# Final RMS norm statistics: splitting the last sum of squares between GPSIMD and VectorE, and moving its TensorE reduction earlier

A Trainium2 kernel in raw Bass, reviewed for correctness before it was run.

## The reference

~~~python
import math
import jax, jax.numpy as jnp
from jax import lax
import numpy as np
D_MODEL = 1024
BATCH = 1
SEQ = 512
DEPTH = 2
MEM_LEN = 256
D_FF = 2816
CONV_CH = 256
CONV_W = 31
SC_CH = 256
SC_W = 3
N_HEADS = 8
HEAD_DIM = 64
ATT_W = N_HEADS * HEAD_DIM
IDX_HEADS = 4
IDX_DIM = 64
TOPK_MAX = 256
Q_BLOCK = 128
ROPE_THETA = 10000.0
XA_HEADS = 4
XA_DIM = D_MODEL // XA_HEADS
MIX_W = CONV_CH + SC_CH + ATT_W
SPLIT_SIZES = (CONV_CH, CONV_CH,
               SC_CH, SC_CH, SC_CH,
               ATT_W, ATT_W, ATT_W,
               IDX_HEADS * IDX_DIM, IDX_DIM, IDX_HEADS)
N_IN = sum(SPLIT_SIZES)
SPLIT_POINTS = tuple(int(v) for v in np.cumsum(SPLIT_SIZES)[:-1])
IDX_SCALE = (IDX_HEADS ** -0.5) * (IDX_DIM ** -0.5)
def rms_norm(x, g, eps=1e-6):
    xf = x.astype(jnp.float32)
    y = xf * lax.rsqrt(jnp.mean(xf * xf, axis=-1, keepdims=True) + eps)
    return (y * g.astype(jnp.float32)).astype(x.dtype)
def layer_norm(x, g, b, eps=1e-5):
    xf = x.astype(jnp.float32)
    mu = jnp.mean(xf, axis=-1, keepdims=True)
    var = jnp.mean(jnp.square(xf - mu), axis=-1, keepdims=True)
    y = (xf - mu) * lax.rsqrt(var + eps)
    return (y * g.astype(jnp.float32) + b.astype(jnp.float32)).astype(x.dtype)
def swiglu(h, w_gate, w_up, w_down):
    return (jax.nn.silu(h @ w_gate) * (h @ w_up)) @ w_down
def causal_dwconv(x, w):
    width, ch = w.shape
    return lax.conv_general_dilated(
        x, w[:, None, :].astype(x.dtype), window_strides=(1,), padding=[(width - 1, 0)],
        dimension_numbers=('NWC', 'WIO', 'NWC'), feature_group_count=ch)
def rope_tables(positions, dim):
    inv_freq = ROPE_THETA ** (-jnp.arange(0, dim, 2, dtype=jnp.float32) / dim)
    ang = positions.astype(jnp.float32)[..., None] * inv_freq
    return jnp.cos(ang), jnp.sin(ang)
def apply_rope(t, cos, sin):
    tf = t.astype(jnp.float32)
    half = tf.shape[-1] // 2
    t1, t2 = tf[..., :half], tf[..., half:]
    c, s = cos[:, :, None, :], sin[:, :, None, :]
    return jnp.concatenate([t1 * c - t2 * s, t2 * c + t1 * s], axis=-1).astype(t.dtype)
def conformer_conv(a_val, a_gate, dw, dw_b, ln_g, ln_b):
    h = a_val * jax.nn.sigmoid(a_gate)
    h = causal_dwconv(h, dw) + dw_b
    return jax.nn.silu(layer_norm(h, ln_g, ln_b))
def short_gated_conv(b_gate, c_gate, h, w):
    return b_gate * causal_dwconv(c_gate * h, w)
def dsa_attention(q, k, v, q_idx, k_idx, w_idx):
    bsz, seq, nh, dh = q.shape
    topk = min(TOPK_MAX, seq // 4)
    nb = seq // Q_BLOCK
    key_pos = jnp.arange(seq)
    b_ar = jnp.arange(bsz)[:, None, None]
    def to_blocks(t):
        return jnp.moveaxis(t.reshape(bsz, nb, Q_BLOCK, *t.shape[2:]), 1, 0)
    q_pos = jnp.arange(seq).reshape(nb, Q_BLOCK)
    def one_block(args):
        qb, qib, wb, tb = args
        logits = jnp.einsum('bqhd,bsd->bqhs', qib, k_idx).astype(jnp.float32)
        score = jnp.einsum('bqh,bqhs->bqs', wb.astype(jnp.float32), jax.nn.relu(logits)) * IDX_SCALE
        causal = key_pos[None, :] <= tb[:, None]
        score = jnp.where(causal[None], score, -jnp.inf)
        top_val, top_idx = lax.top_k(score, topk)
        k_sel = k[b_ar, top_idx]
        v_sel = v[b_ar, top_idx]
        s = jnp.einsum('bqhd,bqkhd->bqhk', qb, k_sel).astype(jnp.float32) * (dh ** -0.5)
        s = jnp.where(jnp.isfinite(top_val)[:, :, None, :], s, -jnp.inf)
        p = jax.nn.softmax(s, axis=-1).astype(v.dtype)
        return jnp.einsum('bqhk,bqkhd->bqhd', p, v_sel)
    out = lax.map(one_block, (to_blocks(q), to_blocks(q_idx), to_blocks(w_idx), q_pos))
    return jnp.moveaxis(out, 0, 1).reshape(bsz, seq, nh * dh)
def memory_cross_attention(h, mem_n, wq, wkv, wo):
    bsz, seq, _ = h.shape
    m = mem_n.shape[1]
    q = (h @ wq).reshape(bsz, seq, XA_HEADS, XA_DIM)
    k, v = jnp.split(mem_n @ wkv, 2, axis=-1)
    k = k.reshape(bsz, m, XA_HEADS, XA_DIM)
    v = v.reshape(bsz, m, XA_HEADS, XA_DIM)
    s = jnp.einsum('bshd,bmhd->bhsm', q, k).astype(jnp.float32) * (XA_DIM ** -0.5)
    p = jax.nn.softmax(s, axis=-1).astype(v.dtype)
    o = jnp.einsum('bhsm,bmhd->bshd', p, v).reshape(bsz, seq, D_MODEL)
    return o @ wo
def first_inputs(seed: int = 0) -> dict:
    key = jax.random.key(seed)
    ks = iter(jax.random.split(key, 32))
    L, D, F = DEPTH, D_MODEL, D_FF
    def w(shape, fan_in):
        return jax.random.normal(next(ks), shape, jnp.float32) * (fan_in ** -0.5)
    def gain(shape):
        return 1.0 + 0.01 * jax.random.normal(next(ks), shape, jnp.float32)
    def bias(shape):
        return 0.01 * jax.random.normal(next(ks), shape, jnp.float32)
    x = jax.random.normal(next(ks), (BATCH, SEQ, D), jnp.float32)
    mem = jax.random.normal(next(ks), (BATCH, MEM_LEN, D), jnp.float32)
    start = jax.random.randint(next(ks), (BATCH, 1), 0, 1024, dtype=jnp.int32)
    positions = (start + jnp.arange(SEQ, dtype=jnp.int32)[None, :]).astype(jnp.int32)
    return {
        "x": x, "mem": mem, "positions": positions,
        "ffn1_norm": gain((L, D)), "ffn1_w_gate": w((L, D, F), D), "ffn1_w_up": w((L, D, F), D),
        "ffn1_w_down": w((L, F, D), F),
        "mix_norm": gain((L, D)), "w_in": w((L, D, N_IN), D),
        "conf_dw": w((L, CONV_W, CONV_CH), CONV_W), "conf_dw_b": bias((L, CONV_CH)),
        "conf_ln_g": gain((L, CONV_CH)), "conf_ln_b": bias((L, CONV_CH)),
        "sc_dw": w((L, SC_W, SC_CH), SC_W),
        "w_out": w((L, MIX_W, D), MIX_W),
        "xa_norm": gain((L, D)), "mem_norm": gain((L, D)),
        "xa_wq": w((L, D, D), D), "xa_wkv": w((L, D, 2 * D), D), "xa_wo": w((L, D, D), D),
        "ffn2_norm": gain((L, D)), "ffn2_w_gate": w((L, D, F), D), "ffn2_w_up": w((L, D, F), D),
        "ffn2_w_down": w((L, F, D), F),
        "final_norm": gain((D,)),
    }
def first_block(x, mem, positions, ffn1_norm, ffn1_w_gate, ffn1_w_up, ffn1_w_down, mix_norm, w_in,
              conf_dw, conf_dw_b, conf_ln_g, conf_ln_b, sc_dw, w_out, xa_norm, mem_norm,
              xa_wq, xa_wkv, xa_wo, ffn2_norm, ffn2_w_gate, ffn2_w_up, ffn2_w_down, final_norm):
    bsz, seq, _ = x.shape
    cos, sin = rope_tables(positions, HEAD_DIM)
    for l in range(DEPTH):
        x = x + 0.5 * swiglu(rms_norm(x, ffn1_norm[l]), ffn1_w_gate[l], ffn1_w_up[l], ffn1_w_down[l])
        h = rms_norm(x, mix_norm[l])
        (a_val, a_gate, b_gate, c_gate, b_h, q, k, v,
         q_idx, k_idx, w_idx) = jnp.split(h @ w_in[l], SPLIT_POINTS, axis=-1)
        y_a = conformer_conv(a_val, a_gate, conf_dw[l], conf_dw_b[l], conf_ln_g[l], conf_ln_b[l])
        y_b = short_gated_conv(b_gate, c_gate, b_h, sc_dw[l])
        q = apply_rope(q.reshape(bsz, seq, N_HEADS, HEAD_DIM), cos, sin)
        k = apply_rope(k.reshape(bsz, seq, N_HEADS, HEAD_DIM), cos, sin)
        v = v.reshape(bsz, seq, N_HEADS, HEAD_DIM)
        q_idx = apply_rope(q_idx.reshape(bsz, seq, IDX_HEADS, IDX_DIM), cos, sin)
        k_idx = apply_rope(k_idx[:, :, None, :], cos, sin)[:, :, 0, :]
        y_c = dsa_attention(q, k, v, q_idx, k_idx, w_idx)
        x = x + jnp.concatenate([y_a, y_b, y_c], axis=-1) @ w_out[l]
        x = x + memory_cross_attention(rms_norm(x, xa_norm[l]), rms_norm(mem, mem_norm[l]),
                                       xa_wq[l], xa_wkv[l], xa_wo[l])
        x = x + 0.5 * swiglu(rms_norm(x, ffn2_norm[l]), ffn2_w_gate[l], ffn2_w_up[l], ffn2_w_down[l])
    return rms_norm(x, final_norm)
RET_HEADS = 4
RET_QK_DIM = 64
RET_V_DIM = 128
RET_CHUNK = 128
DIFF_HEADS = 4
DIFF_HEAD_DIM = 64
DIFF_V_DIM = 2 * DIFF_HEAD_DIM
FFN_HIDDEN = ((int(math.ceil(8 * D_MODEL / 3)) + 255) // 256) * 256
NORM_EPS = 1e-6
RET_Q_W = RET_HEADS * RET_QK_DIM
RET_V_W = RET_HEADS * RET_V_DIM
DIFF_QK_W = DIFF_HEADS * 2 * DIFF_HEAD_DIM
DIFF_V_W = DIFF_HEADS * DIFF_V_DIM
IN_SPLITS = [RET_Q_W, RET_Q_W, RET_V_W, RET_V_W, DIFF_QK_W, DIFF_QK_W, DIFF_V_W]
IN_WIDTH = sum(IN_SPLITS)
MIX_WIDTH = RET_V_W + DIFF_V_W
def rmsnorm(x, g):
    xf = x.astype(jnp.float32)
    y = xf * lax.rsqrt(jnp.mean(xf * xf, axis=-1, keepdims=True) + NORM_EPS)
    return (y * g.astype(jnp.float32)).astype(x.dtype)
def retention_gammas():
    return 1.0 - jnp.exp2(-5.0 - jnp.arange(RET_HEADS, dtype=jnp.float32))
def retention_chunkwise(q, k, v):
    B, S, H, dk = q.shape
    dv = v.shape[-1]
    C = RET_CHUNK
    N = S // C
    dt = q.dtype
    log_g = jnp.log(retention_gammas())
    k = k * jnp.asarray(dk ** -0.5, dt)
    q = q.reshape(B, N, C, H, dk)
    k = k.reshape(B, N, C, H, dk)
    v = v.reshape(B, N, C, H, dv)
    idx = jnp.arange(C, dtype=jnp.float32)
    rel = idx[:, None] - idx[None, :]
    decay = jnp.where(rel[None] >= 0,
                      jnp.exp(jnp.maximum(rel, 0.0)[None] * log_g[:, None, None]),
                      0.0).astype(dt)
    s = jnp.einsum('bnchd,bnshd->bnhcs', q, k) * decay
    inner = jnp.einsum('bnhcs,bnshe->bnche', s, v)
    k_decay = jnp.exp((C - 1 - idx)[:, None] * log_g[None, :]).astype(dt)
    kv = jnp.einsum('bnshd,bnshe->nbhde', k * k_decay[:, :, None], v)
    g_chunk = jnp.exp(C * log_g).astype(dt)[None, :, None, None]
    def step(state, kv_n):
        return g_chunk * state + kv_n, state
    _, states = lax.scan(step, jnp.zeros((B, H, dk, dv), dt), kv)
    q_decay = jnp.exp((idx + 1.0)[:, None] * log_g[None, :]).astype(dt)
    cross = jnp.einsum('bnchd,nbhde->bnche', q * q_decay[:, :, None], states)
    return (inner + cross).reshape(B, S, H, dv)
def alibi_slopes(n):
    return jnp.exp2(-8.0 * jnp.arange(1, n + 1, dtype=jnp.float32) / n)
def diff_attention(q, k, v, lam):
    S = q.shape[1]
    d = q.shape[-1]
    scale = d ** -0.5
    slopes = alibi_slopes(q.shape[2])
    outs = []
    for i in range(S // Q_BLOCK):
        q0 = i * Q_BLOCK
        kend = q0 + Q_BLOCK
        qb = q[:, q0:kend]
        kb = k[:, :kend]
        vb = v[:, :kend]
        s = jnp.einsum('bqhjd,bkhjd->bhjqk', qb, kb).astype(jnp.float32) * scale
        dist = (q0 + jnp.arange(Q_BLOCK, dtype=jnp.float32))[:, None] - jnp.arange(kend, dtype=jnp.float32)[None, :]
        s = s - slopes[None, :, None, None, None] * dist
        s = jnp.where(dist >= 0, s, -jnp.inf)
        p = jax.nn.softmax(s, axis=-1)
        a = p[:, :, 0] - lam * p[:, :, 1]
        outs.append(jnp.einsum('bhqk,bkhe->bqhe', a.astype(vb.dtype), vb))
    return jnp.concatenate(outs, axis=1)
def second_inputs(seed: int = 0) -> dict:
    key = jax.random.key(seed)
    ks = jax.random.split(key, 16)
    f = jnp.float32
    def nrm(k, shape, scale):
        return jax.random.normal(k, shape, f) * scale
    def gain(k, shape):
        return 1.0 + 0.02 * jax.random.normal(k, shape, f)
    return {
        "x": jax.random.normal(ks[0], (BATCH, SEQ, D_MODEL), f),
        "attn_norm": gain(ks[1], (DEPTH, D_MODEL)),
        "w_in": nrm(ks[2], (DEPTH, D_MODEL, IN_WIDTH), D_MODEL ** -0.5),
        "ret_norm": gain(ks[3], (DEPTH, RET_V_DIM)),
        "lambda_q1": nrm(ks[4], (DEPTH, DIFF_HEAD_DIM), 0.1),
        "lambda_k1": nrm(ks[5], (DEPTH, DIFF_HEAD_DIM), 0.1),
        "lambda_q2": nrm(ks[6], (DEPTH, DIFF_HEAD_DIM), 0.1),
        "lambda_k2": nrm(ks[7], (DEPTH, DIFF_HEAD_DIM), 0.1),
        "diff_norm": gain(ks[8], (DEPTH, DIFF_V_DIM)),
        "w_out": nrm(ks[9], (DEPTH, MIX_WIDTH, D_MODEL), MIX_WIDTH ** -0.5),
        "ffn_norm": gain(ks[10], (DEPTH, D_MODEL)),
        "w_gate": nrm(ks[11], (DEPTH, D_MODEL, FFN_HIDDEN), D_MODEL ** -0.5),
        "w_up": nrm(ks[12], (DEPTH, D_MODEL, FFN_HIDDEN), D_MODEL ** -0.5),
        "w_down": nrm(ks[13], (DEPTH, FFN_HIDDEN, D_MODEL), FFN_HIDDEN ** -0.5),
        "final_norm": gain(ks[14], (D_MODEL,)),
    }
def second_block(x, attn_norm, w_in, ret_norm, lambda_q1, lambda_k1, lambda_q2, lambda_k2,
              diff_norm, w_out, ffn_norm, w_gate, w_up, w_down, final_norm):
    B, S, _ = x.shape
    offsets = np.cumsum(IN_SPLITS)[:-1].tolist()
    h = x
    for l in range(DEPTH):
        u = rmsnorm(h, attn_norm[l])
        proj = u @ w_in[l]
        rq, rk, rv, rg, dq, dk, dv = jnp.split(proj, offsets, axis=-1)
        ret = retention_chunkwise(rq.reshape(B, S, RET_HEADS, RET_QK_DIM),
                                  rk.reshape(B, S, RET_HEADS, RET_QK_DIM),
                                  rv.reshape(B, S, RET_HEADS, RET_V_DIM))
        ret = rmsnorm(ret, ret_norm[l]).reshape(B, S, RET_V_W)
        ret = jax.nn.silu(rg) * ret
        lam_init = 0.8 - 0.6 * math.exp(-0.3 * l)
        lam = (jnp.exp(jnp.sum(lambda_q1[l].astype(jnp.float32) * lambda_k1[l].astype(jnp.float32)))
               - jnp.exp(jnp.sum(lambda_q2[l].astype(jnp.float32) * lambda_k2[l].astype(jnp.float32)))
               + lam_init)
        dif = diff_attention(dq.reshape(B, S, DIFF_HEADS, 2, DIFF_HEAD_DIM),
                             dk.reshape(B, S, DIFF_HEADS, 2, DIFF_HEAD_DIM),
                             dv.reshape(B, S, DIFF_HEADS, DIFF_V_DIM), lam)
        dif = (rmsnorm(dif, diff_norm[l]) * (1.0 - lam_init)).reshape(B, S, DIFF_V_W)
        mix = jnp.concatenate([ret, dif], axis=-1)
        h = h + mix @ w_out[l]
        u = rmsnorm(h, ffn_norm[l])
        h = h + (jax.nn.silu(u @ w_gate[l]) * (u @ w_up[l])) @ w_down[l]
    return rmsnorm(h, final_norm)
def setup_inputs(seed=0):
    out = dict(first_inputs(seed))
    for name, value in second_inputs(seed + 1).items():
        if name != "x":
            out[name + "_2"] = value
    return out
def reference(
    x, mem, positions, ffn1_norm, ffn1_w_gate, ffn1_w_up, ffn1_w_down, mix_norm, w_in, conf_dw,
    conf_dw_b, conf_ln_g, conf_ln_b, sc_dw, w_out, xa_norm, mem_norm, xa_wq, xa_wkv, xa_wo,
    ffn2_norm, ffn2_w_gate, ffn2_w_up, ffn2_w_down, final_norm, attn_norm_2, w_in_2, ret_norm_2,
    lambda_q1_2, lambda_k1_2, lambda_q2_2, lambda_k2_2, diff_norm_2, w_out_2, ffn_norm_2,
    w_gate_2, w_up_2, w_down_2, final_norm_2,
):
    x = first_block(
        x, mem, positions, ffn1_norm, ffn1_w_gate, ffn1_w_up, ffn1_w_down, mix_norm, w_in,
        conf_dw, conf_dw_b, conf_ln_g, conf_ln_b, sc_dw, w_out, xa_norm, mem_norm, xa_wq,
        xa_wkv, xa_wo, ffn2_norm, ffn2_w_gate, ffn2_w_up, ffn2_w_down, final_norm,
    )
    return second_block(
        x, attn_norm_2, w_in_2, ret_norm_2, lambda_q1_2, lambda_k1_2, lambda_q2_2, lambda_k2_2,
        diff_norm_2, w_out_2, ffn_norm_2, w_gate_2, w_up_2, w_down_2, final_norm_2,
    )
_drawn_inputs = setup_inputs
def setup_inputs(seed=0):
    import zlib
    import numpy as np
    out = dict(_drawn_inputs(seed))
    spreads = {}
    factors = {'ffn1_norm': 3.291,
     'conf_ln_g': 4.903,
     'conf_ln_b': 4.841,
     'xa_norm': 8.0,
     'mem_norm': 8.0,
     'ffn2_norm': 5.337,
     'final_norm': 3.314,
     'ret_norm_2': 17.005,
     'diff_norm_2': 12.894,
     'ffn_norm_2': 2.979,
     'final_norm_2': 8.119}
    for name, (base, spread) in spreads.items():
        noise = np.random.default_rng([zlib.crc32(name.encode()), seed]).standard_normal(out[name].shape)
        drawn = base * np.exp(spread * noise) if base else spread * noise
        out[name] = __import__('jax').numpy.asarray(drawn.astype(out[name].dtype))
    for name, factor in factors.items():
        out[name] = (out[name] * factor).astype(out[name].dtype)
    return out
~~~

## The kernel before

This version passed the check below.

Parts that the change does not touch are left out, as marked.

~~~python
import math
from contextlib import ExitStack, contextmanager
import numpy as np
import concourse.bass as bass
from concourse import mybir
F32 = mybir.dt.float32
F32R = mybir.dt.float32r
I32 = mybir.dt.int32
ACT = mybir.ActivationFunctionType
ALU = mybir.AluOpType
AX_X = mybir.AxisListType.X
P = 128
S = 512
D = 1024
F = 2816
KT = D // P
NQ = S // P
MEM = 256
RING = 4
CH = KT * P
BIG = 1e30
TAKEN = -3e38
EPS = 1e-6
LN_EPS = 1e-5
TAPS, SC_TAPS = 31, 3
TOPK = 128
ROUNDS = TOPK // 8
PAD, SC_PAD = TAPS - 1, SC_TAPS - 1
MADE, ADDED = 2 * TAPS, 2 * TAPS - 2
LOG_GAMMA = [math.log(1.0 - 2.0 ** (-5 - h)) for h in range(4)]
SLOPE = [2.0 ** (-8.0 * (h + 1) / 4) for h in range(4)]
LAM_INIT = [0.8 - 0.6 * math.exp(-0.3 * m) for m in range(2)]
TWO_PI = (6.28125, 0.0019350051879882812, 2 * math.pi - 6.28125 - 0.0019350051879882812)
ROUND = 1.5 * 2 ** 23
C_ID, C_ONE, C_ROT, C_DIST, C_NEG, C_DEC, C_BIG, C_INV = 0, 128, 256, 384, 896, 1408, 1920, 2048
C_N = C_INV + 1
G_FFN1, G_FINAL, G_MIX, G_XA, G_MEM, G_FFN2, G_ATTN2, G_FINAL2, G_FFNN2 = 0, 16, 24, 40, 56, 72, 88, 104, 112
G_DW, G_DWB = 128, 252
G_JOINT = 280
G_LNG, G_LNB, G_SC, G_RET, G_DIF = 256, 260, 264, 276, 278
G_N = 3 * P
# ... lines 42 to 45 left out
C_AV, C_AG, C_BG, C_CG, C_BH, C_Q, C_K, C_V = 3, 5, 7, 9, 11, 13, 17, 21
C_V2 = C_V + 2
IN2 = [12, 16, 20, 21, 13, 17, 22, 23, 14, 18, 0, 2, 15, 19, 4, 5, 1, 3, 6, 7, 8, 9, 10, 11]
D_Q, D_K, D_V = [0, 4, 8, 12], [1, 5, 9, 13], [2, 6]
R_Q, R_K, R_V, R_G = [10, 16], [11, 17], [14, 18], 20
VALUES2 = [c + e for c in D_V + R_V for e in range(2)]
ITEM0 = 4
R_SLOTS = [12, 13, 14, 15, 18, 19, 20, 21]
R_HEADS = {16: (0, 1), 22: (2, 3)}
R_BACK = {20: (0, 1)}
F_GROUPS = [(0, 8), (8, 8), (16, 6)]
F_TILES = F // P
N_FFN = 2 * F_TILES + KT * len(F_GROUPS)
O_MIX = N_FFN
O_OUT = O_MIX + len(IN1)
O_WQ = O_OUT + 8
O_KV = O_WQ + 8
O_WO = O_KV + 16
O_FFN2 = O_WO + 8
N_L1 = O_FFN2 + N_FFN
O2_OUT = 24
O2_FFN = O2_OUT + 8
N_L2 = O2_FFN + N_FFN
L1_AT = [0, N_L1]
FREE = -1
L2_AT = [2 * N_L1, 2 * N_L1 + N_L2]
assert all((n + c) % RING < 3 for n in L2_AT for c in D_V + R_V)
LAG = 3
ROPES, SCORES1, TRANS1, PV1, PVMM1 = 3, 32, 48, 12, 8
EARLY = 4
TAP_STEPS = range(7, 24)
# ... lines 77 to 79 left out
ROUNDS_AT = [0] * 3 + [2, 2, 1, 3, 3, 4, 3, 3, 3] + [2] * 4 + [1, 1, 1, 2, 2, 3]
LATE_ROUNDS = [0, 2, 4]
LATE_BLOCKS = {0: (0,), 1: (1,), 2: (2, 3)}
LATE_PARTS = (8, 9, 12, 14)
# ... lines 84 to 86 left out
WTILES = [0, 128, 384, 768]
# ... lines 88 to 126 left out
def two_blocks(nc, A, out):
    ctx = ExitStack()
    with ctx:
        def sb(name, shape, dt=F32):
            return ctx.enter_context(nc.sbuf_tensor(name, shape, dt))
        def sem(name):
            return ctx.enter_context(nc.semaphore(name))
# ... lines 134 to 142 left out
        with ExitStack() as operands:
            u_hi, u_lo, h_hi, h_lo = (
                operands.enter_context(nc.sbuf_tensor(n, [P, KT * S], F32R)) for n in ("u_hi", "u_lo", "h_hi", "h_lo"))
        spare = sb("spare", [P, 4 * KT * S])
        U_HI, U_LO, H_HI = 0, KT, 2 * KT
        bank = [ctx.enter_context(nc.psum_tensor(f"bank{i}", [P, S], F32)) for i in range(8)]
# ... lines 149 to 153 left out
        def block_at(p, t, banks=None):
            o = banks[t // 2] if banks else bank[(p.slot + t // 2) % RING]
            return o[:, t % 2 * 2 * P:t % 2 * 2 * P + 2 * P]
        def view(at, n):
            return mem[:, at:at + n]
        def tile(t, k, n=1):
            if isinstance(k, int):
                return t[:, k * S:(k + n) * S]
            return t[:, bass.ds(k * S, n * S)]
        def col(k):
            return par[:, k:k + 1] if isinstance(k, int) else par[:, bass.ds(k, 1)]
        def f32(ap):
            return ap.bitcast(F32)
        ident, rot = const[:, C_ID:C_ID + P], const[:, C_ROT:C_ROT + P]
        ones = const[:, C_ONE:C_ONE + P]
        one = const[:, C_ONE:C_ONE + 1]
        y_buf = [view(13572, S), view(14084, S)]
        square, diag = y_buf
        rope_t = view(14596, S)
        sumsq = rope_t
        conv = [view(15108, S), view(15620, S)]
        gate_t, tanh_t, up_t = view(0, S), view(S, S), view(2 * S, S)
        pair_s = [[tile(spare, U_HI + 2 * b + i) for i in range(2)] for b in range(4)]
        early_s = [[spare[:, S * k + at:S * k + at + P * (i + 1)] for k, at in to]
                   for i, to in enumerate((((H_HI, 0), (H_HI, P)), ((H_HI + 1, 0), (H_HI + 1, 2 * P)), ((3 * KT, 0), (3 * KT + 1, 0))))]
        def pair_of(i):
            return early_s[i] if i < 3 else pair_s[i % 4]
        px = [tile(spare, U_HI + 4 + i)[:, 0:MEM] for i in range(4)]
        q_t, k_t, v_t = view(0, 2048), view(2048, 2048), view(4096, 2048)
        work = [view(6144 + WTILES[t], P * (t + 1)) for t in range(NQ)]
        pt = [[view(7424 + 1664 * i, 2048) for i in range(2)],
              [spare[:, U_LO * S + 1664 * i:U_LO * S + 1664 * i + 2048] for i in range(2)]]
        q_idx = [view(7424 + S * h, S) for h in range(2)]
        halves = q_idx
        a_pad = [view(9472 + (PAD + S) * i, PAD + S) for i in range(2)]
        k_idx = view(10556, S)
        tap_t = [tile(spare, H_HI + 6 + i) for i in (0, 1, KT, KT + 1)]
# ... lines 191 to 232 left out
        big = small[:, 119:120]
        mem_var, mem_inv = small[:, 120:122], small[:, 122:124]
        j_var, j_inv = ln_var, ln_inv
        D_BANK = ((4, 5), (0, 1))
        X_BANK = (4, 5, 6, 7, 1, 2, 3, 4)
        R_BANK = (6, 5)
        I_BANK = (4, 5, 6, 7)
        S_BANK, T_BANK = (4, 5, 3), (6, 7)
        raw_in = [sem(f"raw_in{i}") for i in range(RING)]
        setup_in, x_landed, mem_landed, stored = sem("setup_in"), [sem(f"x_landed{t}") for t in range(NQ)], sem("mem_landed"), sem("stored")
        j_squared, j_diag_set, j_bc, j_set, z_rounded = (sem(n) for n in ("j_squared", "j_diag_set", "j_bc", "j_set", "z_rounded"))
        y_scaled = [sem(f"y_scaled{t}") for t in range(NQ)]
        first_in, par_in_set, x_squared = sem("first_in"), sem("par_in_set"), sem("x_squared")
        rounded = sem("rounded")
        split = sem("split")
        tiles = sem("tiles")
        taken = sem("taken")
        u_rounded, u_ready = sem("u_rounded"), sem("u_ready")
        sq_sum = sem("sq_sum")
        stat_mm, stat_var, stat_inv, stat_diag, stat_bc, rstd_set = (
            sem(n) for n in ("stat_mm", "stat_var", "stat_inv", "stat_diag", "stat_bc", "rstd_set"))
        x_set, x_tr = sem("x_set"), sem("x_tr")
        par_tr, par_set, tab_set, pool_set = sem("par_tr"), sem("par_set"), sem("tab_set"), sem("pool_set")
        tab_sin, lam_exp = sem("tab_sin"), sem("lam_exp")
        f_tanh, f_prod, f_rounded, f_ready = sem("f_tanh"), sem("f_prod"), sem("f_rounded"), sem("f_ready")
        rot_mm, roped, changed = sem("rot_mm"), sem("roped"), [sem(f"changed{i}") for i in range(2)]
        topped = sem("topped")
        r_inv, p_early = sem("r_inv"), sem("p_early")
        k_low, sined, cosined = sem("k_low"), sem("sined"), sem("cosined")
        wi_tr, wi_set = sem("wi_tr"), sem("wi_set")
        idx_mm, idx_relu, idx_add = sem("idx_mm"), sem("idx_relu"), sem("idx_add")
        pads, a_tanh, a_glu = sem("pads"), sem("a_tanh"), sem("a_glu")
        tap_made, tap_added = sem("tap_made"), sem("tap_added")
        y_made, y_rounded, y_ready = sem("y_made"), sem("y_rounded"), sem("y_ready")
        v_mm, v_set = sem("v_mm"), sem("v_set")
        ln_mean, ln_cent, ln_sq, ln_mm, ln_v, ln_i, ln_d, ln_bc, ln_y, ln_z, ln_t = (
            sem(n) for n in ("ln_mean", "ln_cent", "ln_sq", "ln_mm", "ln_v", "ln_i", "ln_d", "ln_bc", "ln_y", "ln_z", "ln_t"))
# ... lines 270 to 282 left out
        W = {n: A[n].rearrange("l (k p) n -> l p k n", p=P) for n in (
# ... lines 284 to 287 left out
        def _(sp_e):
# ... lines 289 to 293 left out
            def load_ffn(n, l, gate, up, down, ahead=0):
                for f0, fn in F_GROUPS:
# ... lines 296 to 302 left out
                    n = n + 8
            def load_plain(n, l, name, chunks, first=0, values=False):
                with sp_e.Fori(0, chunks // 4) as i:
                    for j in range(4):
# ... lines 307 to 334 left out
            for l in range(2):
# ... lines 336 to 348 left out
                load_plain(n + O_KV, l, "xa_wkv", 8)
                load_plain(n + O_KV + 8, l, "xa_wkv", 8, first=8, values=True)
                load_plain(n + O_WO, l, "xa_wo", 8)
                load_ffn(n + O_FFN2, l, "ffn2_w_gate", "ffn2_w_up", "ffn2_w_down")
            for l in range(2):
# ... lines 354 to 356 left out
                load_plain(n + O2_OUT, l, "w_out_2", 8)
                load_ffn(n + O2_FFN, l, "w_gate_2", "w_up_2", "w_down_2")
            for t in (0, 2, 1, 3):
                sp_e.wait_ge(y_scaled[t], 1)
# ... lines 361 to 363 left out
        def _(pe):
            mm = nc.tensor.matmul
            def chunk(p, rhs_hi, rhs_lo, kn=KT, last=None, n=S, ks=None, order=None, to=None, after=None):
                order = order or range(kn)
                ks = ks or order
                if ks[0] == order[0]:
                    pe.wait_ge(split, p.no + RING + 1)
                    if after is None:
                        pe.wait_ge(taken, p.no + 1)
                    elif after is not FREE:
                        pe.wait_ge(taken, after + RING + 1)
                s = p.slot
                for k in ks:
                    if last is not None and k >= kn - 2:
                        pe.wait_ge(last[0], last[1] - (kn - 1 - k))
                    w = slice(k * P, (k + 1) * P)
                    r = slice(k * n, (k + 1) * n)
                    o = (to or bank[s])[:, 0:n]
                    mm(o, w_hi[:, s, w], rhs_hi[:, r], start=k == order[0], stop=False)
                    mm(o, w_hi[:, s, w], rhs_lo[:, r], start=False, stop=False)
                    ins = mm(o, w_lo[:, s, w], rhs_hi[:, r], start=False, stop=k == order[-1])
                if ks[-1] == order[-1]:
                    ins.then_inc(tiles, 1)
            def stat(q):
                pe.wait_ge(sq_sum, 8 * q)
                for t in range(NQ):
                    ins = mm(bank[7][:, t:t + 1], sumsq[:, t * P:(t + 1) * P], one, start=True, stop=True)
                if q == 8:
                    for t in range(NQ):
                        ins = mm(bank[7][:, NQ + t:NQ + t + 1], j_sum[:, t * P:(t + 1) * P], one, start=True, stop=True)
                ins.then_inc(stat_mm, 1)
            def spread(q):
                pe.wait_ge(stat_diag, q + 1)
                mm(bank[7][:, :], ones, diag, start=True, stop=True).then_inc(stat_bc, 1)
            def first_two(p, q, j, **kw):
                last = (u_ready, 8 * q + 8)
                if j == 0:
                    pe.wait_ge(u_ready, 8 * q + 6)
                chunk(p, u_hi, u_lo, last=last if j == 0 else None)
                if j == 0 and q and q != 8:
                    stat(q)
                if j == 1 and q and q != 8:
                    spread(q)
            def result_transpose(k):
                pe.wait_ge(z_rounded, k + 1)
# ... lines 409 to 413 left out
            def ffn(n, q, f, end=False):
                for g, (f0, fn) in enumerate(F_GROUPS):
# ... lines 416 to 425 left out
                                pe.wait_ge(x_set, KT)
                                pe.wait_ge(par_in_set, 16 * 15)
                                for t in range(3):
                                    ins = nc.tensor.transpose(bank[6][:, t * P:(t + 1) * P], par_in[:, t * P:(t + 1) * P], ident)
                                ins.then_inc(par_tr, 1)
                            if not q and j == 2:
                                spread(0)
                    with pe.Fori(1 if g == 0 else 0, fn // 2) as i:
                        for j in range(4):
                            chunk(At(n + j, i), u_hi, u_lo)
                    n = n + 2 * fn
                    pe.wait_ge(f_ready, F_TILES * f + f0 + fn - 2)
                    if end and g == len(F_GROUPS) - 1:
                        for k in range(KT):
                            chunk(At(n + k), h_hi, h_lo, kn=fn, last=(f_ready, F_TILES * f + (f0 + fn)) if k == 0 else None)
                            if k >= 2:
                                result_transpose(k - 2)
                        result_transpose(6)
                        result_transpose(7)
                        continue
                    with pe.Fori(0, 2) as i:
                        for j in range(4):
                            chunk(At(n + j, i), h_hi, h_lo, kn=fn,
                                  last=(f_ready, F_TILES * f + (f0 + fn)) if j == 0 else None)
                    n = n + 8
            def plain(at, chunks, hi, lo, n=S, last=None):
                if last is not None:
                    pe.wait_ge(last[0], last[1] - 2)
                    for j in range(4):
                        chunk(At(at + j), hi, lo, n=n, last=last if j == 0 else None)
                with pe.Fori(0 if last is None else 1, chunks // 4) as i:
                    for j in range(4):
                        chunk(At(at + j, i), hi, lo, n=n)
            def rotate(r0, r, n, src, rows=P):
                pe.wait_ge(taken, n + RING + 1)
                if r >= 2:
                    pe.wait_ge(roped, r0 + r - 1)
                mm(bank[R_BANK[r % 2]][0:rows, :], rot[0:rows, 0:rows], src[0:rows, :], start=True, stop=True).then_inc(rot_mm, 1)
            def transposes(e, src, blocks, to, width=P):
                for j in range(blocks):
                    ins = nc.tensor.transpose(bank[to][:, j * P:(j + 1) * P], src[:, j * P:(j + 1) * P], ident)
                ins.then_inc(e, 1)
            def values(p, hi, lo, blocks, outs, last, n=S, after=None):
# ... lines 469 to 474 left out
                for t, o in zip(blocks, outs):
                    for k in range(KT):
                        u = slice(k * n + t * P, k * n + (t + 1) * P)
                        mm(o, hi[:, u], two_slots(w_hi, p, k), start=k == 0, stop=False)
                        mm(o, hi[:, u], two_slots(w_lo, p, k), start=False, stop=False)
                        ins = mm(o, lo[:, u], two_slots(w_hi, p, k), start=False, stop=k == KT - 1)
                    if t == last:
                        ins.then_inc(tiles, 2)
# ... lines 483 to 503 left out
            for l in range(2):
                L = L1_AT[l]
# ... lines 506 to 508 left out
                for c in range(C_V2):
# ... lines 510 to 527 left out
                    if 3 <= p < 6:
                        for i in range(4 * p - 12, 4 * p - 8):
                            t, h = 1 + i // 4, i % 4
                            rows = slice(64 * (h % 2), 64 * (h % 2) + 64)
                            if i >= 4:
                                pe.wait_ge(idx_relu, 12 * l + i - 3)
                            mm(bank[I_BANK[i % 4]][:, 0:P * (t + 1)], q_idx[h // 2][rows, t * P:(t + 1) * P],
                               k_idx[rows, 0:P * (t + 1)], start=True, stop=True).then_inc(idx_mm, 1)
                s0, t0 = SCORES1 * l, TRANS1 * l
                def pv_pair(c):
# ... lines 538 to 542 left out
                    for j in range(NQ):
                        for e in range(2):
                            at = j * S + 64 * (2 * c + e)
                            ins = mm(turned[2][64 * e:64 * e + 64, j * P:S], v_t[:, at:at + 64],
                                     pt[c % 2][e][:, j * S:j * 3 * P + S], start=j == 0, stop=j == NQ - 1)
                    ins.then_inc(pv_mm, 1)
                for i in range(16 + LAG + 2):
                    if i < 16:
# ... lines 551 to 557 left out
                        for e in range(2):
                            rows = slice(64 * e, 64 * e + 64)
                            ins = mm(turned[D_BANK[i % 2][e]][:, 0:P * (t + 1)], q_t[rows, c * S + t * P:c * S + (t + 1) * P],
                                     k_t[rows, c * S:c * S + P * (t + 1)], start=True, stop=True)
                        ins.then_inc(s_mm, 1)
                    n = i - LAG
# ... lines 564 to 576 left out
                    if i == 6:
                        pe.wait_ge(taken, n0 + N_IN1 + RING)
                        pe.wait_ge(tap_added, ADDED * (l + 1))
                        mm(turned[3][:, :], ones, conv[0], start=True, stop=False)
                        mm(turned[3][:, :], ones, conv[1], start=False, stop=True).then_inc(ln_mean, 1)
                    if i == 9:
                        pe.wait_ge(ln_sq, 2 * l + 2)
# ... lines 584 to 587 left out
                    if i == 12:
                        pe.wait_ge(ln_d, l + 1)
                        mm(turned[3][:, :], ones, rope_t, start=True, stop=True).then_inc(ln_bc, 1)
                pe.wait_ge(y_ready, 4 * l + 4)
                plain(L + O_OUT, 8, h_hi, h_lo, last=(o_ready, PV1 * l + 4))
# ... lines 593 to 646 left out
            for l in range(2):
                L = L2_AT[l]
# ... lines 649 to 661 left out
                def d_scores(i):
# ... lines 663 to 668 left out
                    for j in range(2):
                        rows = slice(64 * j, 64 * j + 64)
                        ins = mm(bank[4 + j][:, 0:P * (t + 1)], dq_t[rows, at + t * P:at + (t + 1) * P],
                                 dk_t[rows, at:at + P * (t + 1)], start=True, stop=True)
                    ins.then_inc(s_mm, 1)
                def d_transposes(i):
# ... lines 675 to 682 left out
                def d_values(i):
# ... lines 684 to 692 left out
                    for j in range(t + 1):
                        ins = mm(bank[7][:, t * P:(t + 1) * P], d_pt[t][:, j * P:(j + 1) * P],
                                 dv_t[:, j * S + h * P:j * S + (h + 1) * P], start=j == 0, stop=j == t)
                    ins.then_inc(pv_mm, 1)
# ... lines 697 to 700 left out
                def r_scores(r):
# ... lines 702 to 708 left out
                    for x_ in range(2):
                        rows = slice(64 * x_, 64 * x_ + 64)
                        ins = mm(r_bank[x_][:, 0:S - j * P], rk_t[rows, e * S + j * P:e * S + (j + 1) * P],
                                 rq_t[rows, e * S + j * P:(e + 1) * S], start=True, stop=True)
                    ins.then_inc(r_mm, 1)
                def r_values(h):
# ... lines 715 to 718 left out
                    for t in range(NQ):
                        for j in range(t + 1):
                            ins = mm(r_bank[x_][:, t * P:(t + 1) * P], sd[x_][j][:, (t - j) * P:(t - j + 1) * P],
                                     rv_t[:, j * S + h * P:j * S + (h + 1) * P], start=j == 0, stop=j == t)
                    ins.then_inc(rpv_mm, 1)
# ... lines 724 to 729 left out
                for c in range(24):
# ... lines 731 to 740 left out
                    if l == 0 and c == 2:
                        stat(q)
                    if l == 0 and c == 3:
                        spread(q)
                    if l == 0 and c == 4:
                        pe.wait_ge(j_diag_set, 1)
                        pe.wait_ge(rstd_set, q + 1)
                        mm(bank[7][:, :], ones, j_diag, start=True, stop=True).then_inc(j_bc, 1)
                    i = c - ITEM0
                    if 2 <= i < 18:
# ... lines 751 to 771 left out
                blocks_of(23)
                some(1, order[0:3])
                r_back(3)
                pe.wait_ge(r_scaled, 4 * l + 4)
                for c in (2, 3):
                    some(c, order[0:3])
                pe.wait_ge(r_ready, 4 * l + 2)
                for c in range(4):
                    some(c, order[3:5])
                pe.wait_ge(o_ready, o0 + 4)
                for c in range(4):
                    some(c, order[5:6])
                for e in range(2):
                    pe.wait_ge(r_ready, 4 * l + 3 + e)
                    for c in range(4):
                        some(c, order[6 + e:7 + e])
                plain(n0 + 4, 4, h_hi, h_lo)
                ffn(L + O2_FFN, 9 + 2 * l, 4 + l, end=l == 1)
            stat(12)
        @block.scalar
        def _(act):
            a = nc.scalar.activation
            chain = Chain(chain_a)
            def round_weights(p, ahead=RING):
                act.wait_ge(raw_in[p.slot], (p.turn + (1 + ahead // 4)) * 16)
                if ahead:
                    act.wait_ge(tiles, p.no + 1)
                a(w_hi[:, p.slot, :], raw[:, p.slot, :], ACT.Copy).then_inc(rounded, 1)
            def finish(q, k, gain):
                a(tile(u_hi, k), tile(x, k), ACT.Copy, scale=col(gain)).then_inc(u_rounded, 1)
            def keep_rstd(q):
                act.wait_ge(stat_bc, q + 1)
                a(rstd[:, :], bank[7][:, :], ACT.Copy).then_inc(rstd_set, 1)
            def step(p, more=True):
                if more:
                    round_weights(p)
            def ffn(n, q, f, gain, more=True, joint=False):
                for g, (f0, fn) in enumerate(F_GROUPS):
                    def pair(p, f_at, h_at):
# ... lines 811 to 847 left out
                    with act.Fori(0, 2) as i:
                        for j in range(4):
                            down(At(n + j, i), i * 4 + j, True)
                    n = n + 8
            def plain_finish(n, q, gain):
                with act.Fori(0, 2) as i:
                    for j in range(4):
                        step(At(n + j, i))
                        act.wait_ge(taken, At(n + j, i).no + RING + 1)
                        finish(q, i * 4 + j, i * 4 + (gain + j))
            def values_stored(v0, n, c, dst, scales, to=None, more=True):
                p = At(n - c % 2)
                if c % 2:
# ... lines 861 to 897 left out
            for l in range(2):
                L = L1_AT[l]
# ... lines 900 to 1052 left out
            for l in range(2):
                L = L2_AT[l]
# ... lines 1055 to 1058 left out
                def decays(e):
                    if e:
                        act.wait_ge(r_dec, 8 * l + 4)
                    for x_ in range(2):
                        a(decay_t[x_], const[:, C_DEC:C_DEC + S], ACT.Exp, scale=LOG_GAMMA[2 * e + x_]).then_inc(dec_set, 1)
                def squares(src, junk, sums, e):
                    for t in range(NQ):
                        ins = a(junk[:, t * P:(t + 1) * P], src[:, t * P:(t + 1) * P], ACT.Square, accum_out=sums[:, t:t + 1])
# ... lines 1067 to 1091 left out
                for c in range(24):
# ... lines 1093 to 1102 left out
                    if c in VALUES2:
                        k = VALUES2.index(c)
                        values_stored(v0 + k // 4 * 2, L + c, k % 4, dv_t if k < 4 else rv_t, token_scale,
                                      to=turned[0:2] if c >= 12 else turned[2:4], more=False)
                    if 2 <= i < 18:
                        d_copy(i - 2)
                    for h in R_HEADS.get(c - 1, ()):
                        r_scale(h)
                    if i >= 6 and i % 4 == 2:
                        h = (i - 6) // 4
                        act.wait_ge(pv_mm, pv0 + 4 * h + 4)
                        squares(bank[7], d_z, d_var[:, 4 * h:4 * h + 4], d_squared)
                    for h in R_HEADS.get(c, ()):
                        act.wait_ge(rpv_mm, 4 * l + h + 1)
                        squares(turned[2 + h % 2], r_z[h % 2], r_var[:, 4 * h:4 * h + 4], r_squared)
                    for h in R_BACK.get(c, ()):
                        r_copy(h)
# ... lines 1120 to 1146 left out
                plain_finish(L + O2_OUT, 9 + 2 * l, G_FFNN2 + 8 * l)
                ffn(L + O2_FFN, 9 + 2 * l, 4 + l, G_ATTN2 + 8 * (l + 1), more=l == 0)
            act.wait_ge(stat_inv, 13)
            act.wait_ge(x_set, 24)
# ... lines 1151 to 1154 left out
        def _(v):
# ... lines 1156 to 1162 left out
            def scaled(dst, p, factor=1.0, src=None):
                v.wait_ge(tiles, p.no + 1)
                stt(dst, (src or bank[p.slot])[:, :], factor, rstd[:, :], ALU.mult, ALU.mult).then_inc(taken, 1)
            def values_taken(v0, n, c, dst, scales, to=None, more=True):
                p, at = At(n - 1), 3 * S + c // 2 * 2 * P
                v.wait_ge(tiles, p.no + 2)
# ... lines 1169 to 1202 left out
            def ffn(n, q, f, gain, factor, more=True):
                for g, (f0, fn) in enumerate(F_GROUPS):
# ... lines 1205 to 1224 left out
                        up(At(n + 1), 0, 0)
                        rest_of_weights(At(n + 2))
                        gate(At(n + 2), 1)
                        if not q:
                            tables()
                        up(At(n + 3), 1, 1)
                    with chain.loop(v, 1 if g == 0 else 0, fn // 2, 2) as i:
                        for jj in range(2):
                            rest_of_weights(At(n + 2 * jj, i))
                            gate(At(n + 2 * jj, i), i * 2 + (f0 + jj))
                            up(At(n + 2 * jj + 1, i), i * 2 + (f0 + jj), i * 2 + jj)
                    n = n + 2 * fn
                    end = g == len(F_GROUPS) - 1
                    if end and not more:
                        for k in range(KT):
                            residual(At(n + k), k, factor)
                            if k < 4:
                                rest_of_weights(At(n + k))
                            if k >= 3:
                                result(k - 3)
                        for k in range(5, KT):
                            result(k)
                        continue
                    with v.Fori(0, 2) as i:
                        for j in range(4):
                            residual(At(n + j, i), i * 4 + j, factor)
                            rest_of_weights(At(n + j, i))
                            if end:
                                finish(q + 1, i * 4 + j, i * 4 + (gain + j))
                    n = n + 8
            def plain_finish(n, q, gain):
                with v.Fori(0, 2) as i:
                    for j in range(4):
                        residual(At(n + j, i), i * 4 + j, 1.0)
                        rest_of_weights(At(n + j, i))
                        finish(q, i * 4 + j, i * 4 + (gain + j))
            def normalise(i, p, s_at):
# ... lines 1262 to 1312 left out
            for l in range(2):
                L = L1_AT[l]
# ... lines 1315 to 1552 left out
            for l in range(2):
                L = L2_AT[l]
# ... lines 1555 to 1670 left out
                plain_finish(L + O2_OUT, 9 + 2 * l, G_FFNN2 + 8 * l)
                ffn(L + O2_FFN, 9 + 2 * l, 4 + l, G_ATTN2 + 8 * (l + 1), 0.5, more=l == 0)
            v.wait_ge(stat_mm, 12)
            ts(var, bank[7][:, 0:NQ], 1.0 / D, EPS, ALU.mult, ALU.add).then_inc(stat_var, 1)
# ... lines 1675 to 1680 left out
        def _(pool):
            tt, ts = nc.gpsimd.tensor_tensor, nc.gpsimd.tensor_scalar
            chain = Chain(chain_p)
            def add_square(k):
                chain.done(pool, tt(square, tile(x, k), tile(x, k), ALU.mult))
                tt(sumsq, sumsq, square, ALU.add).then_inc(sq_sum, 1)
            def clear_sum():
                chain.done(pool, nc.gpsimd.memset(sumsq, 0.0))
            def squares(n, q):
                pool.wait_ge(taken, n + RING + 1)
                clear_sum()
                if q == 8:
                    chain.done(pool, nc.gpsimd.memset(j_sum, 0.0))
                with chain.loop(pool, 0, 2, 8 if q == 8 else 4) as i:
                    for j in range(4):
                        if q == 8:
                            pool.wait_ge(j_squared, i * 4 + (j + 1))
                            chain.done(pool, tt(j_sum, j_sum, tile(j_sq, i * 4 + j), ALU.add))
                        pool.wait_ge(taken, At(n + j, i).no + RING + 1)
                        if j:
                            pool.wait_ge(sq_sum, 8 * (q - 1) + 4 * i + (j - 1) + 1)
                        add_square(i * 4 + j)
                    pool.wait_ge(sq_sum, 8 * (q - 1) + 4 * i + 4)
            def norm_inv(q):
                pool.wait_ge(stat_var, q + 1)
                if q == 8:
                    chain.done(pool, tt(j_inv, j_var, minus_half[:, 0:NQ], ALU.pow))
                tt(inv, var, minus_half[:, 0:NQ], ALU.pow).then_inc(stat_inv, 1)
            nc.gpsimd.memset(par_in[:, 2 * P:3 * P], 0.0).then_inc(pool_set, 1)
            nc.gpsimd.memset(minus_half, -0.5).then_inc(pool_set, 1)
            nc.gpsimd.memset(half_pi, math.pi / 2).then_inc(pool_set, 1)
            nc.gpsimd.memset(big, BIG).then_inc(pool_set, 1)
            pool.wait_ge(pool_set, 3)
            norm_inv(0)
            for l in range(2):
                L = L1_AT[l]
                turned = from_slot(L + O_OUT)
                squares(L + N_FFN - 8, 4 * l + 1)
                r0, n0 = ROPES * l, L + O_MIX
                norm_inv(4 * l + 1)
# ... lines 1721 to 1723 left out
                for c in range(4, N_IN1):
                    for n in taps_at(c):
                        if n < 2:
                            continue
                        pool.wait_ge(tap_made, MADE * l + n + 1)
                        if n >= 4:
                            pool.wait_ge(tap_added, ADDED * l + n - 3)
                        tt(conv[n % 2], conv[n % 2], tap_t[n % 4], ALU.add).then_inc(tap_added, 1)
                pool.wait_ge(taken, n0 + C_Q + RING)
                pool.wait_ge(tap_added, ADDED * (l + 1))
                for c in range(2):
                    g = G_SC + 2 * SC_TAPS * l + c
                    chain.done(pool, ts(yb_t[c], c_pad[c][:, 0:S], col(g), None, ALU.mult))
                    for j in (1, 2):
                        chain.done(pool, ts(sc_t, c_pad[c][:, j:j + S], col(g + 2 * j), None, ALU.mult))
                        chain.done(pool, tt(yb_t[c], yb_t[c], sc_t, ALU.add))
                    tt(yb_t[c], yb_t[c], b_gate[c], ALU.mult).then_inc(y_made, 1)
                    pool.wait_ge(y_made, 2 * l + c + 1)
                for c in range(2):
                    pool.wait_ge(ln_cent, 2 * l + c + 1)
                    tt(y_buf[c], conv[c], conv[c], ALU.mult).then_inc(ln_sq, 1)
                pool.wait_ge(ln_v, l + 1)
                tt(ln_inv, ln_var, minus_half[:, 0:NQ], ALU.pow).then_inc(ln_i, 1)
                squares(L + O_OUT, 4 * l + 2)
                norm_inv(4 * l + 2)
                pool.wait_ge(mem_sq, 2 * l + 2)
                chain.done(pool, ts(mem_var, mem_var, 1.0 / D, EPS, ALU.mult, ALU.add))
                tt(mem_inv, mem_var, minus_half[:, 0:2], ALU.pow).then_inc(mem_i, 1)
                squares(L + O_WO, 4 * l + 3)
                norm_inv(4 * l + 3)
                squares(L + O_FFN2 + N_FFN - 8, 4 * l + 4)
                norm_inv(4 * l + 4)
            for l in range(2):
                L = L2_AT[l]
                turned = from_slot(L + O2_OUT)
                if l:
                    norm_inv(8 + 2 * l)
                def power(var_, c, ready, count, e):
                    pool.wait_ge(ready, count)
                    tt(var_[:, c], var_[:, c], minus_half[:, c], ALU.pow).then_inc(e, 1)
                for h in range(2):
                    power(d_var, slice(4 * h, 4 * h + 4), d_var_set, 4 * l + h + 1, d_inv_set)
                power(r_var, slice(0, 8), r_var_set, 2 * l + 1, r_inv_set)
                for h in (2, 3):
                    power(d_var, slice(4 * h, 4 * h + 4), d_var_set, 4 * l + h + 1, d_inv_set)
                power(r_var, slice(8, 16), r_var_set, 2 * l + 2, r_inv_set)
                squares(L + O2_OUT, 9 + 2 * l)
                norm_inv(9 + 2 * l)
                squares(L + O2_FFN + N_FFN - 8, 10 + 2 * l)
            norm_inv(12)
INPUTS = [
    "x", "mem", "positions", "ffn1_norm", "ffn1_w_gate", "ffn1_w_up", "ffn1_w_down", "mix_norm", "w_in", "conf_dw",
    "conf_dw_b", "conf_ln_g", "conf_ln_b", "sc_dw", "w_out", "xa_norm", "mem_norm", "xa_wq", "xa_wkv", "xa_wo",
    "ffn2_norm", "ffn2_w_gate", "ffn2_w_up", "ffn2_w_down", "final_norm", "attn_norm_2", "w_in_2", "ret_norm_2",
    "lambda_q1_2", "lambda_k1_2", "lambda_q2_2", "lambda_k2_2", "diff_norm_2", "w_out_2", "ffn_norm_2",
    "w_gate_2", "w_up_2", "w_down_2", "final_norm_2",
]
def kernel(**inputs):
    import concourse.bacc as bacc
    from concourse.bass_utils import run_bass_kernel_spmd as run
    nc = bacc.Bacc("TRN2", target_bir_lowering=False, num_devices=1)
    arrays = {f"in_{name}": np.ascontiguousarray(inputs[name]) for name in INPUTS}
    arrays["in_consts"] = constants()
    aps = {name[3:]: nc.dram_tensor(name, a.shape, mybir.dt.from_np(a.dtype), kind="ExternalInput").ap()
           for name, a in arrays.items()}
    out = nc.dram_tensor("out", (1, S, D), F32, kind="ExternalOutput").ap()
    two_blocks(nc, aps, out)
# ... lines 1791 to 1793 left out
~~~

## The change

The change shortens the tail of the kernel, where the final norm waits for GPSIMD to square and add all eight feature tiles of `x`. GPSIMD now adds only tiles 0 to 6 for norm 12. VectorE squares tile 7 into a buffer of its own, `last_square`, right after it finishes that tile's residual. TensorE adds the two parts by accumulating two matmuls per token block in bank 7, and issues this before the last result transpose so that the variance is ready sooner.

~~~diff
--- before.py
+++ after.py
@@ -168,8 +168,9 @@
         ones = const[:, C_ONE:C_ONE + P]
         one = const[:, C_ONE:C_ONE + 1]
         y_buf = [view(13572, S), view(14084, S)]
         square, diag = y_buf
+        last_square = view(15108, S)
         rope_t = view(14596, S)
         sumsq = rope_t
         conv = [view(15108, S), view(15620, S)]
         gate_t, tanh_t, up_t = view(0, S), view(S, S), view(2 * S, S)
@@ -247,9 +248,9 @@
         split = sem("split")
         tiles = sem("tiles")
         taken = sem("taken")
         u_rounded, u_ready = sem("u_rounded"), sem("u_ready")
-        sq_sum = sem("sq_sum")
+        sq_sum, last_squared = sem("sq_sum"), sem("last_squared")
         stat_mm, stat_var, stat_inv, stat_diag, stat_bc, rstd_set = (
             sem(n) for n in ("stat_mm", "stat_var", "stat_inv", "stat_diag", "stat_bc", "rstd_set"))
         x_set, x_tr = sem("x_set"), sem("x_tr")
         par_tr, par_set, tab_set, pool_set = sem("par_tr"), sem("par_set"), sem("tab_set"), sem("pool_set")
@@ -384,11 +385,15 @@
                     ins = mm(o, w_lo[:, s, w], rhs_hi[:, r], start=False, stop=k == order[-1])
                 if ks[-1] == order[-1]:
                     ins.then_inc(tiles, 1)
             def stat(q):
-                pe.wait_ge(sq_sum, 8 * q)
+                pe.wait_ge(sq_sum, 8 * q - (q == 12))
+                if q == 12:
+                    pe.wait_ge(last_squared, 1)
                 for t in range(NQ):
-                    ins = mm(bank[7][:, t:t + 1], sumsq[:, t * P:(t + 1) * P], one, start=True, stop=True)
+                    ins = mm(bank[7][:, t:t + 1], sumsq[:, t * P:(t + 1) * P], one, start=True, stop=q < 12)
+                    if q == 12:
+                        ins = mm(bank[7][:, t:t + 1], last_square[:, t * P:(t + 1) * P], one, start=False, stop=True)
                 if q == 8:
                     for t in range(NQ):
                         ins = mm(bank[7][:, NQ + t:NQ + t + 1], j_sum[:, t * P:(t + 1) * P], one, start=True, stop=True)
                 ins.then_inc(stat_mm, 1)
@@ -440,8 +445,9 @@
                             chunk(At(n + k), h_hi, h_lo, kn=fn, last=(f_ready, F_TILES * f + (f0 + fn)) if k == 0 else None)
                             if k >= 2:
                                 result_transpose(k - 2)
                         result_transpose(6)
+                        stat(12)
                         result_transpose(7)
                         continue
                     with pe.Fori(0, 2) as i:
                         for j in range(4):
@@ -786,9 +792,8 @@
                     for c in range(4):
                         some(c, order[6 + e:7 + e])
                 plain(n0 + 4, 4, h_hi, h_lo)
                 ffn(L + O2_FFN, 9 + 2 * l, 4 + l, end=l == 1)
-            stat(12)
         @block.scalar
         def _(act):
             a = nc.scalar.activation
             chain = Chain(chain_a)
@@ -1239,8 +1244,10 @@
                         for k in range(KT):
                             residual(At(n + k), k, factor)
                             if k < 4:
                                 rest_of_weights(At(n + k))
+                            if k == KT - 1:
+                                tt(last_square, tile(x, k), tile(x, k), ALU.mult).then_inc(last_squared, 1)
                             if k >= 3:
                                 result(k - 3)
                         for k in range(5, KT):
                             result(k)
@@ -1768,9 +1775,19 @@
                     power(d_var, slice(4 * h, 4 * h + 4), d_var_set, 4 * l + h + 1, d_inv_set)
                 power(r_var, slice(8, 16), r_var_set, 2 * l + 2, r_inv_set)
                 squares(L + O2_OUT, 9 + 2 * l)
                 norm_inv(9 + 2 * l)
-                squares(L + O2_FFN + N_FFN - 8, 10 + 2 * l)
+                if l:
+                    n = L + O2_FFN + N_FFN - 8
+                    pool.wait_ge(taken, n + RING + 1)
+                    clear_sum()
+                    for k in range(KT - 1):
+                        pool.wait_ge(taken, n + k + RING + 1)
+                        if k:
+                            pool.wait_ge(sq_sum, 8 * 11 + k)
+                        add_square(k)
+                else:
+                    squares(L + O2_FFN + N_FFN - 8, 10)
             norm_inv(12)
 INPUTS = [
     "x", "mem", "positions", "ffn1_norm", "ffn1_w_gate", "ffn1_w_up", "ffn1_w_down", "mix_norm", "w_in", "conf_dw",
     "conf_dw_b", "conf_ln_g", "conf_ln_b", "sc_dw", "w_out", "xa_norm", "mem_norm", "xa_wq", "xa_wkv", "xa_wo",
~~~

## The check

The check is the build for the chip, then a run in the instruction-level simulator with its race detector on. The run must end, and the outputs must be finite and agree with the reference within bounds. The ways it can end:

A. it passes
B. a data race: two accesses to the same memory (SBUF, PSUM or DRAM) that nothing orders, a PSUM bank conflict among them
C. a semaphore race: a wait that different increments can meet, or an increment or clear that is not ordered with a wait and can change what the wait sees
D. deadlock or hang: instructions wait on each other for ever, whether the build finds the cycle, the simulator stops, or the run times out
E. NaN or inf turns up in an output or on the way
F. wrong values: finite, but they differ from the reference by more than the check allows
G. a read of memory that was never written or still holds another tile's data, or an access out of bounds
H. the build refuses the kernel: no space, an operand or instruction that the hardware rules do not allow, or a check of the builder such as low-precision accumulation
I. the chip stops the program with an error

## The review, before the run

**Ordering on VectorE around tile 7 (least trusted).** In the `end and not more` branch, trip k = 7 runs `residual(At(n + k), k, factor)`. The guard `if k < 4` skips `rest_of_weights`. The next instruction is `tt(last_square, tile(x, k), tile(x, k), ALU.mult)`.

The residual updates `tile(x, 7)` in place and signals completion through `taken`. The square reads the same 512 columns on the same engine, and no wait stands between them in the visible code. The Trainium skill's VectorE page says that the drain after a Vector op does not make a same-engine read-after-write safe, and reports stale tails when no semaphore intervenes.

This kernel follows that rule elsewhere:
- Pool puts `chain.done` between the write of `square` and its use.
- Pool waits on `sq_sum` before touching `sumsq` again.
- Pool waits on `pool_set` before using its own memset.
- VectorE has `chain.loop(v, ...)` in the FFN.

The other readers of a fresh residual go through `taken`. Pool waits `n + k + RING + 1`, and ACT's `plain_finish` waits on `taken` before it reads `x`. The new reader needs `v.wait_ge(taken, n + 7 + RING + 1)` and does not have it. `residual` itself is not shown, so a completion wait inside it is possible. It is unlikely, because its `taken` increment serves the other engines.

**`sq_sum` counts.** Norms 1 to 11 give 88. The new Pool loop adds seven, making 95. `stat(12)` waits `8 * q - (q == 12)` = 95. Inside the loop, `8 * 11 + k` for k = 1..6 waits for exactly the previous add, as the old loop did. Safe.

**`last_squared`.** One increment, one wait for 1, a single producer. Safe.

**Pool path.** `clear_sum` still waits for tile 0 to be taken and is closed by `chain.done`. The last add has no wait after it on Pool. `norm_inv(12)` waits for `stat_var` 13, which comes after TensorE has read the sum. The `l == 0` branch still runs `squares(..., 10)`.

**Bank 7.** Each column runs `start=True, stop=False` on `sumsq`, then `start=False, stop=True` on `last_square`, before the next column starts. A later start clears the bank's written bits but not its data, so finished columns survive. `ins` ends as the last matmul, so `stat_mm` reaches 12 only after all eight. VectorE reads `bank[7][:, 0:NQ]` after that wait.

The bank used by `result_transpose` is not shown. The old order put `stat(12)` straight after transpose 7 with no visible wait for its evacuation, so transpose 7 can hardly have used bank 7.

**Deadlock.** TensorE issues chunk 7 and transposes 0 to 6 before `stat(12)`. VectorE reaches `residual(7)` after `result(0..3)`, which need only earlier transposes, and it squares before `result(4)`. Pool needs only `taken`. `result(7)` needs transpose 7, which follows `stat(12)`, and nothing in `stat(12)` needs `result(7)`. No cycle found.

**Buffer `last_square`.** It aliases `conv[0]` at 15108, one tile past `sumsq` at 14596, with no overlap with `square` or `diag`. The convolution use belongs to the first block and is long finished. The second-block and output views are partly hidden, so a small risk of overlap remains.

**Shapes, dtypes, numerics.** The slices are 128 x 128 against `one`, as for `sumsq`. Splitting the sum changes only rounding. `tt` in the vector block comes from a hidden line, a small build risk.

The doubtful place is thus one unordered write and read of `x[:, 3584:4096]` on VectorE. Values may come out right in a simulator that executes in order, but the race detector should report it.

Chances: A 0.21, B 0.69, C 0.02, D 0.02, E 0.01, F 0.02, G 0.01, H 0.02, I 0.00.

Forecast: B.

## The result

The version failed with a data race.

~~~text
RaceCondition: Single-core race (core 0)
READ(x) without proper synchronization with prior op WRITE(x) which is DVE instruction #2775, but this READ is only synchronized with DVE instructions through #2772.
Prior Instruction I-26734 : DVE TensorScalarPtr wait:S[tiles]>=602 out=[dt.float32@x_set+3584:[[4096, 128], [1, 512]]] in=[dt.float32@bank1_set:[[512, 128], [1, 512]], 0.5, dt.float32@x_set+3584:[[4096, 128], [1, 512]]] op0=AluOpType.mult reverse0=False op1=AluOpType.add reverse1=False apply_transpose=False is_tensor_scalar_addr=False is_scalar_tensor_tensor=True is_tensor_tensor_scan=False negate_second_output=False  update:S[taken]++1
Current Instruction I-26735 : DVE TensorTensor out=[dt.float32@mem_set+15108:[[16140, 128], [1, 512]]] in=[dt.float32@x_set+3584:[[4096, 128], [1, 512]], dt.float32@x_set+3584:[[4096, 128], [1, 512]]] op=AluOpType.mult  update:S[last_squared]++1
~~~

## The repair

A later version passed the same check. Against the failing version:

~~~diff
--- before.py
+++ after.py
@@ -1240,18 +1240,19 @@
                             up(At(n + 2 * jj + 1, i), i * 2 + (f0 + jj), i * 2 + jj)
                     n = n + 2 * fn
                     end = g == len(F_GROUPS) - 1
                     if end and not more:
                         for k in range(KT):
                             residual(At(n + k), k, factor)
                             if k < 4:
                                 rest_of_weights(At(n + k))
                             if k == KT - 1:
+                                v.wait_ge(taken, n + k + RING + 1)
                                 tt(last_square, tile(x, k), tile(x, k), ALU.mult).then_inc(last_squared, 1)
                             if k >= 3:
                                 result(k - 3)
                         for k in range(5, KT):
                             result(k)
                         continue
                     with v.Fori(0, 2) as i:
                         for j in range(4):
                             residual(At(n + j, i), i * 4 + j, factor)
~~~

## Why

The fault is one line added to VectorE's last down-projection loop: `tt(last_square, tile(x, k), tile(x, k), ALU.mult).then_inc(last_squared, 1)`. It runs at k = KT - 1 = 7, after `residual(At(n + k), k, factor)`. For k = 7 the guard `if k < 4` skips `rest_of_weights`. Nothing is therefore issued between the residual and the square, and no wait is placed between them.

The tool's message fits this trip:
- `tile(x, k)` starts at column 512k, and 512 * 7 = 3584, the offset `x_set+3584` in both instructions.
- The prior instruction waits for `tiles` >= 602, so its chunk number is 601 if the residual waits `p.no + 1` like the other consumers shown. Its slot is 601 % 4 = 1, which matches `bank1_set`.
- The prior instruction is the in-place residual, 0.5 times the bank plus `x`. It writes `x` and increments `taken`.
- The current instruction writes `mem_set+15108`, which is `last_square`. It carries no wait, and I-26734 and I-26735 are consecutive.

The write is DVE instruction #2775. When the square is issued, VectorE has observed its own completions only through #2772. The residual's `taken` increment does record its completion, but VectorE never waits for it before reading. In this check, program order on VectorE does not order a write before a later read.

The move of tile 7 from Pool to VectorE created the fault. Pool's old loop waited on `taken` for each tile before squaring it, and Pool's new loop still does so for tiles 0 to 6 (`pool.wait_ge(taken, n + k + RING + 1)`). The square of tile 7 moved to another engine and its wait did not move with it.

The repair adds exactly one line, `v.wait_ge(taken, n + k + RING + 1)`, before the square. With n + 7 = 601 and RING = 4 it waits for 606. By the convention Pool uses, that count is reached when chunk 601 has been taken, that is, when residual 7 completes. The residual precedes the wait in VectorE's own code and needs nothing after it, so the wait can be met. It is a cure: it puts a completion wait on the producing instruction between the write and the read, and it hides nothing from the checker.

All else in the change stayed as it was in the version that passed. That covers the 95 for `sq_sum`, the single `last_squared` increment, the two-part accumulation in bank 7, the aliased buffer at 15108, and the earlier `stat(12)`. None of these had a part in the failure.

The evidence does not show which wait gave VectorE its knowledge of #2772, because the bodies of `residual` and `result` are left out. It also does not show whether the output values of the failing version were right, since the race was reported first.

## On a chip

Possibly. The Trainium skill's VectorE page says the drain after an operation does not make a same-engine read-after-write safe, and measured stale scalars and stale tile tails on trn2; a stale read here would put wrong tile-7 squares into the final norm of some tokens. The measured cases read a scalar or only the tail just after the write, while here both instructions stream the same 512 columns, so actual harm for this pair is not shown.

## The review in hindsight

The forecast was right, and it named the line and the wait that the repair adds. What decided it was following trip k = 7: `rest_of_weights` is skipped, the residual writes `tile(x, 7)`, and the next instruction reads it. The review then compared this with the other readers of a fresh residual that are shown, on Pool and ACT, which wait on `taken`.

It also kept open that the hidden `residual` might contain a completion wait. The message settles that point: the residual and the square are consecutive instructions and only an earlier completion had been observed.

One support was weaker than it was made to look. `chain.loop(v, ...)` and Pool's `chain.done` were cited as cases where the kernel orders an engine's own accesses, but the body of `Chain` is left out. Pool's visible waits on `sq_sum` and `pool_set` carried the argument without them. The counts for `sq_sum`, bank 7 and the deadlock trace were closed correctly, and the repaired version passed with them unchanged.

## What to carry to other kernels

When a change moves work from one engine to another, list the waits the work had on its old engine and check that each has a counterpart on the new one. If the new engine is also the producer, and is not TensorE, program order does not replace the wait: the race detector reported this same-engine read-after-write, and the Trainium skill's VectorE page says that the drain does not make such a read safe and that AWS's compiler treats it as needing a semaphore. The producer's existing completion semaphore can serve, as it did here, with one added wait placed after the producer in the same code order; check that the awaited count cannot be reached before that producer completes.
